# A change to a kernel

A Trainium2 kernel in Tile. Each change is traced through the code before it is run; then its result is given, and at the end why.

## The inputs

From the reference program:

~~~python
D_MODEL = 1024
BATCH = 1
SEQ = 256
DEPTH = 2
N_HEADS = 8
N_KV_HEADS = 2
HEAD_DIM = 64
Q_PER_KV = N_HEADS // N_KV_HEADS
ATTN_WIDTH = N_HEADS * HEAD_DIM
KV_WIDTH = N_KV_HEADS * HEAD_DIM
N_BRANCH = 3
CMP_LEN = 32
CMP_STRIDE = 16
CMP_HIDDEN = 128
SEL_LEN = 64
SEL_TOPK = 16
N_LOCAL_SEL = 2
WINDOW = 512
Q_BLOCK = 64
CONV_WIDTH = D_MODEL // 2
CONV_KERNEL = 31
MIX_WIDTH = ATTN_WIDTH + CONV_WIDTH
IN_WIDTH = ATTN_WIDTH + 6 * KV_WIDTH + N_HEADS * N_BRANCH + 2 * CONV_WIDTH
ROPE_THETA = 500000.0
ROPE_DIM = HEAD_DIM // 4
D_FF = 7 * D_MODEL // 2
N_EXPERTS = 8
TOP_K = 2
MOE_BLOCK = 128
EPS = 1e-6
kernel_name = "hybrid_nsa_conformer_moe"
_drawn_inputs = setup_inputs
def setup_inputs(seed: int = 0) -> dict:
    key = jax.random.key(seed)
    keys = list(jax.random.split(key, 32))
    def nrm(i, shape, scale):
        return scale * jax.random.normal(keys[i], shape, jnp.float32)
    n_dense = (DEPTH + 1) // 2
    n_moe = DEPTH // 2
    x = nrm(0, (BATCH, SEQ, D_MODEL), 1.0)
    offsets = jax.random.randint(keys[1], (BATCH, 1), 0, 2048, dtype=jnp.int32)
    positions = offsets + jnp.arange(SEQ, dtype=jnp.int32)[None, :]
    return {
        "x": x,
        "positions": positions,
        "attn_norm_g": 1.0 + nrm(2, (DEPTH, D_MODEL), 0.02),
        "ffn_norm_g": 1.0 + nrm(3, (DEPTH, D_MODEL), 0.02),
        "w_in": nrm(4, (DEPTH, D_MODEL, IN_WIDTH), D_MODEL ** -0.5),
        "w_out": nrm(5, (DEPTH, MIX_WIDTH, D_MODEL), MIX_WIDTH ** -0.5),
        "q_norm_g": 1.0 + nrm(6, (DEPTH, HEAD_DIM), 0.02),
        "k_norm_g": 1.0 + nrm(7, (DEPTH, N_BRANCH, HEAD_DIM), 0.02),
        "cmp_pos_k": nrm(8, (DEPTH, CMP_LEN, HEAD_DIM), 0.1),
        "cmp_w1_k": nrm(9, (DEPTH, CMP_LEN * HEAD_DIM, CMP_HIDDEN), (CMP_LEN * HEAD_DIM) ** -0.5),
        "cmp_w2_k": nrm(10, (DEPTH, CMP_HIDDEN, HEAD_DIM), CMP_HIDDEN ** -0.5),
        "cmp_pos_v": nrm(11, (DEPTH, CMP_LEN, HEAD_DIM), 0.1),
        "cmp_w1_v": nrm(12, (DEPTH, CMP_LEN * HEAD_DIM, CMP_HIDDEN), (CMP_LEN * HEAD_DIM) ** -0.5),
        "cmp_w2_v": nrm(13, (DEPTH, CMP_HIDDEN, HEAD_DIM), CMP_HIDDEN ** -0.5),
        "conv_w": nrm(14, (DEPTH, CONV_KERNEL, CONV_WIDTH), CONV_KERNEL ** -0.5),
        "conv_b": nrm(15, (DEPTH, CONV_WIDTH), 0.02),
        "conv_ln_g": 1.0 + nrm(16, (DEPTH, CONV_WIDTH), 0.02),
        "conv_ln_b": nrm(17, (DEPTH, CONV_WIDTH), 0.02),
        "ffn_w_gate": nrm(18, (n_dense, D_MODEL, D_FF), D_MODEL ** -0.5),
        "ffn_w_up": nrm(19, (n_dense, D_MODEL, D_FF), D_MODEL ** -0.5),
        "ffn_w_down": nrm(20, (n_dense, D_FF, D_MODEL), D_FF ** -0.5),
        "moe_router": nrm(21, (n_moe, D_MODEL, N_EXPERTS), D_MODEL ** -0.5),
        "moe_w_gate": nrm(22, (n_moe, N_EXPERTS, D_MODEL, D_FF), D_MODEL ** -0.5),
        "moe_w_up": nrm(23, (n_moe, N_EXPERTS, D_MODEL, D_FF), D_MODEL ** -0.5),
        "moe_w_down": nrm(24, (n_moe, N_EXPERTS, D_FF, D_MODEL), D_FF ** -0.5),
    }
def setup_inputs(seed=0):
    import zlib
    import numpy as np
    out = dict(_drawn_inputs(seed))
    spreads = {}
    factors = {'q_norm_g': 5.735, 'k_norm_g': 4.23, 'cmp_pos_k': 7.492, 'conv_ln_b': 3.154}
    for name, (base, spread) in spreads.items():
        noise = np.random.default_rng([zlib.crc32(name.encode()), seed]).standard_normal(out[name].shape)
        drawn = base * np.exp(spread * noise) if base else spread * noise
        out[name] = jnp.asarray(drawn.astype(out[name].dtype))
    for name, factor in factors.items():
        out[name] = (out[name] * factor).astype(out[name].dtype)
    return out
~~~

## The kernel

This version passes the check below. Parts that the changes do not touch are left out, as marked.

~~~python
import math
from contextlib import ExitStack
import numpy as np
import concourse.bass as bass
import concourse.tile as tile
from concourse import mybir
from concourse.bass import ds
from concourse._compat import with_exitstack
F32 = mybir.dt.float32
F32R = mybir.dt.float32r
I32 = mybir.dt.int32
BF16 = mybir.dt.bfloat16
# ... lines 13 to 29 left out
NE = 8
# ... lines 31 to 61 left out
def trunk(ctx: ExitStack, tc: tile.TileContext, x, positions, attn_norm_g, ffn_norm_g, w_in, w_out,
# ... lines 63 to 69 left out
    rawp = ctx.enter_context(tc.tile_pool(name="rawp", bufs=RAW))
    wp = ctx.enter_context(tc.tile_pool(name="wp", bufs=WB))
# ... lines 72 to 76 left out
    pacc = ctx.enter_context(tc.tile_pool(name="pacc", bufs=2, space=PSUM))
# ... lines 78 to 84 left out
        return pacc.tile([P, 2, 512], F32, name=name, tag="acc")
    def w_rows(w, k0, nk, c0, ncol):
        return w[k0 * P:(k0 + nk) * P, c0:c0 + ncol].rearrange("(k p) c -> p k c", p=P)
    def in_items(layer):
        w = w_in[layer]
        its = [(w_rows(w, 0, DK, 512, 256), DK, 256)]
# ... lines 91 to 96 left out
        parts = {"ph0": cmp1, "kv": rows(768), "uA": conv_in(0), "uB": conv_in(1), "kvc": its, "gt": []}
        its = rows(0)
        for name in dict.fromkeys(SEQ.split()):
            its += parts.get(name, [])
        return its + [(w_rows(w_out[layer], kk * 2, 2, 0, D), 2, D) for kk in range(4)]
    def mix_items(wg, wu, wd, fc):
        its = []
# ... lines 104 to 126 left out
    class Stream:
        def __init__(self):
            self.raws, self.parts, self.loaded, self.freed, self.split = {}, [], 0, 0, 0
# ... lines 130 to 133 left out
                r = rawp.tile([P, 2048], F32, name="raw").rearrange("p (a n) -> p a n", a=na)
# ... lines 135 to 147 left out
        def convert(self, upto):
            while self.split < min(upto, 2 * len(self.order[0])):
# ... lines 150 to 156 left out
                h = wp.tile([P, per, nn], F32R, name="wh", tag="wh")
# ... lines 158 to 160 left out
                self.parts += [(self.split, h[:, a], lo[:, a]) for a in range(per)]
# ... lines 162 to 164 left out
        def take(self, ahead=WB):
            if not self.parts:
                self.convert(self.split + 1)
            g, h, lo = self.parts.pop(0)
# ... lines 169 to 385 left out
    for layer in range(DEPTH):
        phase = ExitStack()
        act = phase.enter_context(tc.tile_pool(name="attn", bufs=1))
        sm = phase.enter_context(tc.tile_pool(name="attn_sm", bufs=2))
# ... lines 390 to 410 left out
        def q_head(k):
            ws.append(stream.take(0))
# ... lines 413 to 513 left out
        for pair in range(2):
            nd = NDT[pair]
            ng = nd + NPT[pair]
            vs.append([lambda c=c, j=j: tap_v(c, j) for j in range(nd) for c in (2 * pair, 2 * pair + 1)])
            ps.append([lambda pair=pair, j=j, nd=nd, ng=ng: tap_p(pair, j, j == nd, j == ng - 1)
                       for j in range(nd, ng)])
            gs.append([lambda c=c, j=j, ng=ng: tap_g(c, j, j == ng) for j in range(ng, CONV_K)
# ... lines 521 to 815 left out
        def out_mm(w, kf, b):
            if len(pout) == b:
                pout.append(acc_bank("pout"))
# ... lines 819 to 874 left out
        sm = phase.enter_context(tc.tile_pool(name="mixer_sm", bufs=2))
# ... lines 876 to 894 left out
        if layer % 2 == 0:
# ... lines 896 to 915 left out
            def ffn_in(fc, beside=None):
                banks = []
                for bank in (bank_a, bank_b):
# ... lines 919 to 927 left out
                    banks.append(pbk)
# ... lines 929 to 936 left out
            def ffn_first():
                pg = [bank_a("pgt") for _ in range(NB)]
                ws = []
                def head(k):
                    ws.append(stream.take(0))
# ... lines 942 to 949 left out
                for k in range(DK):
                    w = stream.take()
                    for b in range(NB):
                        token_mm(pu[b], w, b, k)
                        if k < 1:
                            sgs.append(sm.tile([P, 512], F32, name="sgt", tag="sg"))
# ... lines 956 to 1031 left out
        slot = act.tile([P, NB, NE], F32, name="slot")
        nc.vector.scalar_tensor_tensor(slot.rearrange("p b e -> p (b e)"), ppos[:, :2 * NE], 1.0,
                                       sel.rearrange("p b e -> p (b e)"), op0=ALU.add, op1=ALU.mult)
        nc.vector.tensor_scalar(slot, slot, 1.0, None, op0=ALU.subtract)
# ... lines 1036 to 1117 left out
        def moe_in(e, fc, beside):
# ... lines 1119 to 1122 left out
            for bank in (bank_a, bank_b):
                pg = bank("pg")
                for k in range(DK):
# ... lines 1126 to 1133 left out
                    if k % 4 == 1 and spread:
                        spread.pop(0)()
                if (e, fc) == (0, 0) and bank is bank_a:
                    slot_scale()
                pgu.append(pg)
            for j in range(2 if last else 1):
                fs = slice(j * 256, (j + 1) * 256) if last else slice(0, 512)
                nc.vector.scalar_tensor_tensor(sg[:, fs], pgu[1][:, fs], srs[e], sg[:, fs],
                                               op0=ALU.mult, op1=ALU.mult)
            return sg
        def moe_tr(e, fc, sg):
            fh = mx2.tile([P, 4, P], F32R, name="fh")
            fl = mx2.tile([P, 4, P], F32R, name="fl")
            if (e, fc) == (NE - 1, 6):
                for j in range(2):
                    pt = bank_a("pt").rearrange("p (k t) -> p k t", k=4)[:, :2]
                    for k in range(2):
                        nc.tensor.transpose(pt[:, k], sg[:, (2 * j + k) * P:(2 * j + k + 1) * P], ident)
                    evac_split(fh[:, 2 * j:2 * j + 2], fl[:, 2 * j:2 * j + 2], pt)
                    stream.more()
            else:
                transpose_split(sg, fh, fl, bank_a)
            hid[e, fc] = fh, fl
        def moe_out(e, fc, amid=None):
            fh, fl = hid.pop((e, fc))
            if fc == 0:
                pds[e] = [acc_bank("pd")[:, 0] for _ in range(2)] if e == NE - 1 else acc_bank("pd")
            pd = pds[e] if e == NE - 1 else [pds[e][:, n] for n in range(2)]
            def mm(w, k, n):
                ns = slice(n * 512, (n + 1) * 512)
                mm3(pd[n], fh[:, k], fl[:, k], w[0][:, ns], w[1][:, ns], fc == 0 and k == 0, fc == 6 and k == 3)
            if (e, fc) != (NE - 1, 6):
                for k in range(4):
                    w = stream.take()
                    if amid and k == 2:
                        amid()
                    for n in range(2):
                        mm(w, k, n)
                if fc == 6:
                    scaled(e, 0)
                    scaled(e, 1)
            else:
                ws = stream.take_group(4)
                for n in range(2):
                    for k in range(3):
                        mm(ws[k], k, n)
                for n in range(2):
                    mm(ws[3], 3, n)
                    scaled(e, n)
        ohTs, ys, pcs = {}, {}, {}
        def turn_one_hot(e):
            pt = bank_b("poh").rearrange("p (b t) -> p b t", b=4)
            for b in range(NB):
                nc.tensor.transpose(pt[:, b], ohs[e // 2].bitcast(F32)[:, b, e % 2], ident)
            ohTs[e] = sm.tile([P, NB, P], F32R, name="ohT")
            nc.scalar.copy(ohTs[e], pt[:, :NB])
        def scaled(e, n):
            if n == 0:
                ys[e] = [nsm.tile([P, D], F32R, name=name, tag="xn") for name in ("yh", "yl")]
            yh, yl = [y[:, n * 512:(n + 1) * 512] for y in ys[e]]
            pd = pds[e][n] if e == NE - 1 else pds[e][:, n]
            nc.scalar.activation(yh, pd, AF.Copy, scale=sgate[e])
            nc.vector.scalar_tensor_tensor(yl, pd, sgate[e], yh.bitcast(F32),
                                           op0=ALU.mult, op1=ALU.subtract)
        def combine(e, n, b):
            ns = slice(n * 512, (n + 1) * 512)
            yh, yl = [y[:, ns] for y in ys[e]]
            if e == NE - 1:
                pc = bank_b("pcomb")
            else:
                if (n, b) == (0, 0):
                    pcs[e] = acc_bank("pcomb")
                pc = pcs[e][:, b]
            nc.tensor.matmul(pc, ohTs[e][:, b], yh, start=True, stop=False)
            nc.tensor.matmul(pc, ohTs[e][:, b], yl, start=False, stop=True)
            nc.vector.tensor_tensor(xt[:, b, ns], xt[:, b, ns], pc, op=ALU.add)
            if e == NE - 1:
                nc.sync.dma_start(out[0, b * P:(b + 1) * P, ns], xt[:, b, ns])
        prev = None
        beside, spread = [], []
        parts = [(n, b) for n in range(2) for b in range(NB)]
# ... lines 1215 to 1221 stand in the diff
                if fc == 2 and e % 2 == 1 and e + 1 < NE:
                    beside += gather((e + 1) // 2, (bank_b, bank_b))
                if fc == 4 and (e == 0 or e % 2 == 1 and e + 1 < NE):
                    beside += slot_values((e + 1) // 2)
                if fc == 5:
                    beside += [lambda e=e: turn_one_hot(e)]
                if down_first(layer, NE - 1 - e, fc):
                    moe_out(*prev)
                    sg = moe_in(e, fc, beside)
                    moe_tr(e, fc, sg)
                else:
                    sg = moe_in(e, fc, beside)
                    if prev is not None:
                        moe_out(*prev, lambda: moe_tr(e, fc, sg))
                    else:
                        beside += [lambda: None, lambda e=e, fc=fc, sg=sg: moe_tr(e, fc, sg)]
                run_side(2)
                prev = e, fc
        moe_out(*prev)
        for n, b in parts:
            combine(NE - 1, n, b)
        manual.close()
        n_over = nc.values_load(ostat_i[0:1, 3:4], min_val=0, max_val=3)
        def raw_tile(src, shape):
            r = rawp.tile([P, 2048], F32, name="raw").rearrange("p (a n) -> p a n", a=shape[0])
            nc.sync.dma_start(r, src)
            return r
        with tc.For_i(0, n_over) as j:
            e = nc.values_load(ostat_i[0:1, ds(j, 1)], engines=[mybir.EngineType.SP], min_val=0, max_val=NE - 1)
            io = sm.tile([P, P], F32, name="io", tag="gt", bufs=1)
            nc.vector.tensor_scalar(io, iot, float(P), None, op0=ALU.add)
            og = sm.tile([P, NB, 2], F32, name="og")
            nc.vector.tensor_copy(og[:, :, 0], ogate[:, :, ds(j, 1)].rearrange("p b o -> p (b o)"))
            nc.vector.tensor_copy(og[:, :, 1], rs)
            o2h = sm.tile([P, NB, 2, P], F32R, name="o2h", tag="oh")[:, :, 0]
            for b in range(NB):
                nc.vector.tensor_scalar(o2h[:, b], io, oslot[:, b, ds(j, 1)], None, op0=ALU.is_equal)
            o2f = o2h.bitcast(F32)
            pog = bank_b("pog")
            pot = bank_a("pot").rearrange("p (b t) -> p b t", b=4)
            for b in range(NB):
                nc.tensor.matmul(pog[:, :2], o2f[:, b], og[:, b], start=(b == 0), stop=(b == NB - 1))
                nc.tensor.transpose(pot[:, b], o2f[:, b], ident)
            og2 = sm.tile([P, 2], F32, name="og2")
            nc.vector.tensor_copy(og2, pog[:, :2])
            oT = sm.tile([P, NB, P], F32, name="oT", tag="ohT")
            nc.vector.tensor_copy(oT, pot[:, :NB])
            xo = act2.tile([P, DK, P], F32, name="xo", tag="actH")
            for k in range(0, DK, 4):
                px = bank_b("px").rearrange("p (k s) -> p k s", k=4)
                for kk in range(4):
                    for m, src in enumerate((hH, hL)):
                        for b in range(NB):
                            nc.tensor.matmul(px[:, kk], src[:, b, (k + kk) * P:(k + kk + 1) * P], o2h[:, b],
                                             start=(m == 0 and b == 0), stop=(m == 1 and b == NB - 1))
                nc.vector.tensor_tensor(xo[:, k:k + 4], px, gT[:, k:k + 4, None].to_broadcast([P, 4, P]), op=ALU.mult)
            pd = acc_bank("pd")
            for fc in range(7):
                pgu = []
                for w in (moe_w_gate, moe_w_up):
                    pg = (bank_a if w is moe_w_gate else bank_b)("pg")
                    for kk in range(2):
                        wr = raw_tile(w[i][ds(e, 1), kk * 512:(kk + 1) * 512, fc * 512:(fc + 1) * 512]
                                         .rearrange("o (k p) c -> p (o k) c", p=P), (4, 512))
                        for k in range(4):
                            kf = kk * 4 + k
                            nc.tensor.matmul(pg, xo[:, kf], wr[:, k], start=(kf == 0), stop=(kf == DK - 1))
                    pgu.append(pg)
                sg = sm.tile([P, 512], F32, name="sgm", bufs=2)
                nc.scalar.activation(sg, pgu[0], AF.Silu, scale=og2[:, 1:2])
                nc.vector.scalar_tensor_tensor(sg, pgu[1], og2[:, 1:2], sg, op0=ALU.mult, op1=ALU.mult)
                pt = bank_a("pt").rearrange("p (k t) -> p k t", k=4)
                for k in range(4):
                    nc.tensor.transpose(pt[:, k], sg[:, k * P:(k + 1) * P], ident)
                fo = mx2.tile([P, 4, P], F32, name="fo", tag="fh")
                nc.vector.tensor_copy(fo, pt)
                for kk in range(2):
                    wr = raw_tile(moe_w_down[i][ds(e, 1), fc * 512 + kk * 256:fc * 512 + kk * 256 + 256]
                                     .rearrange("o (k p) c -> p (o k) c", p=P), (2, D))
                    for k in range(2):
# ... lines 1302 to 1318 left out
def kernel(**inputs):
# ... lines 1320 to 1326 left out
    for name in _INS:
        a = _np.ascontiguousarray(inputs[name])
        arrays[f"in_{name}_dram"] = a
        args.append(nc.dram_tensor(f"in_{name}_dram", a.shape, _mybir.dt.from_np(a.dtype), kind="ExternalInput").ap())
    for i, (shape, dtype) in enumerate(_OUTS):
        dt = _mybir.dt.from_np(_np.dtype(dtype))
        args.append(nc.dram_tensor(f"out_{i}_dram", shape, dt, kind="ExternalOutput").ap())
# ... lines 1334 to 1337 left out
~~~

## The check

Each version is built for the chip and then run in the instruction-level simulator with its race detector on. The run must end, and the outputs must be finite and agree with the reference within bounds. A version can fail by a data race, a semaphore race, a deadlock, NaN or inf, wrong values, a read of memory that it has not written, or a refusal by the build. The simulator fills memory that was never written with NaN and refuses most reads of bytes that still belong to an earlier tile. Tile gives a tile its slot at its first write; tiles of one tag take their slots in the order in which the code first writes them, while other ready work may be reordered; a deadlock over slots is found when the kernel is built.

## Change 1, to the kernel above

~~~diff
--- before.py
+++ after.py
@@ -1215,7 +1215,7 @@
         for e in range(NE):
             for fc in range(7):
                 if fc == 1 and e:
-                    spread += [lambda e=e, n=n, b=b: combine(e - 1, n, b) for n, b in parts]
+                    spread += [f for n, b in parts for f in (lambda: None, lambda e=e, n=n, b=b: combine(e - 1, n, b))]
                 if fc == 1 and e % 2 == 1 and e + 1 < NE:
                     one_hot(e + 1)
                     one_hot(e + 2)
~~~

### Trace

1. The diff has one hunk, at `if fc == 1 and e`. The list added to `spread` grows from four `combine(e - 1, n, b)` closures to eight entries, with `lambda: None` before each combine. It touches the moments at which `combine` runs, and through it tag "acc" in `pacc` (`bufs=2`), `ohTs`, `ys`, `xt`. Shapes and indices inside `combine` are unchanged.

2. Closure binding. The comprehension runs `for n, b in parts for f in (lambda: None, lambda e=e, n=n, b=b: ...)`. The defaults bind e, n and b when each tuple is built, so each entry keeps its own values. Order is none, (0,0), none, (0,1), none, (1,0), none, (1,1), with NB = 256/128 = 2.

3. Rate of consumption. `moe_in` has `for bank in (bank_a, bank_b)`, then `for k in range(DK)` with DK = 1024/128 = 8, and `if k % 4 == 1 and spread: spread.pop(0)()`. The pops fall at k = 1 and 5 of each bank, four per call. Lines 1126 to 1133 are left out; the printed pops are the ones counted.
   Before: all four combines of e-1 ran inside `moe_in(e, 1)`.
   After: `moe_in(e, 1)` runs none, (0,0), none, (0,1). `moe_in(e, 2)` runs none, (1,0), none, (1,1).

4. Does any combine get lost? The list is refilled only at fc == 1 and is empty after fc == 2, so for e = 1, 4 and 7 every combine is still called once. No addition into `xt` is missing, and `combine(NE - 1, n, b)` after the loop still comes last.

5. Do `ohTs` and `ys` survive the extra step? `turn_one_hot(e)` is queued at fc == 5 and `scaled(e, ...)` runs after `moe_out(e, 6)`, in iteration (e+1, 0). The next writers in the printed lines come at fc == 5 and in iteration (e+2, 0). Moving the n = 1 half to fc == 2 stays ahead of both.

6. Slots of "acc". `return pacc.tile([P, 2, 512], F32, name=name, tag="acc")` gives 4 KiB per partition, two banks; two slots make four banks.
   Middle trip, e = 4: `pds[3]` is last read by `scaled(3, 0)` and `scaled(3, 1)` in iteration (4,0). In (4,1), combine (0,0) takes `pcs[3] = acc_bank("pcomb")`. If `moe_out(4, 0)` follows `moe_in(4, 1)`, `pds[4]` takes the slot of `pds[3]`. `pcs[3]` now lives until fc == 2, but two tiles fit in two slots. This trip closes.

7. Last trip, e = 7. At fc == 0 of the down product, `pds[e] = [acc_bank("pd")[:, 0] for _ in range(2)] if e == NE - 1`: two tiles, hence both slots. `moe_out(7, 0)` is called in iteration (7,1), as `prev` is then (7,0).
   Before: without `down_first`, `moe_in(7, 1)` had run all four combines of expert 6, so `pcs[6]` had no further accessor and both slots came free.
   After: only combine(6, 0, 0) and (6, 0, 1) precede. The call `moe_out(7, 0, ...)` writes pd[0] into the slot of `pds[6]`; pd[1] then needs the slot of `pcs[6]`.

8. Who releases `pcs[6]`? Its remaining accessors are combine(6, 1, 0) and (6, 1, 1), which write and read `pcs[e][:, b]` again. They come in `moe_in(7, 2)`, after all of `moe_out(7, 0)`. The first pd[1] matmul is at k = 0, n = 1 and waits for a release that later TensorE instructions must bring. MATMULs start and complete in program order, as the Trainium skill's TensorE page states, so a matmul emitted in code order blocks those combines for ever.

9. Can `down_first` alter this? Its body is left out. If it were true at (7,1), `moe_out(7, 0)` would take both slots even before `pcs[6]` is first written, and those pd tiles live until `scaled(7, n)`; the wait would be no shorter.

10. Could the combines be hoisted? Their data (`ohTs[6]`, `ys[6]`, `xt`) is ready and they write no new tile, so a scheduler free to pass the blocked matmul could run them first. The section sits inside something closed by `manual.close()`, whose opening is left out, so whether order is fixed there is not shown.

11. Weighing: closures, totals and lifetimes outside "acc" hold. The one fault is a slot cycle at expert 7: pd[1] needs the slot of `pcs[6]`, whose release lies behind it on TensorE. Hoisting is the only escape. The forecast is a deadlock found at build.

Verdict before the run: it deadlocks (chance of passing: 22 in 100).

### Result

The version deadlocked.

~~~text
DeadlockException: Deadlock detected!
Tile pd_13599 (needed by I-13607, InstMatmult from kernel.py::226) is waiting for a slot of tag 'acc' of pool 'pacc' (bufs=2); all of that tag's slots are held by pcomb_13532, pd_13598.
Tile wh_13612 (needed by I-13614, InstTensorCopy from kernel.py::159) is waiting for a slot of tag 'wh' (without tag= or offset=, a tile's tag is its name) of pool 'wp' (bufs=4); all of that tag's slots are held by wh_13562, wh_13572, wh_13587, wh_13600.
Tile raw_13641 (needed by I-13642, InstDMACopy from kernel.py::139) is waiting for a slot of tag 'raw' (without tag= or offset=, a tile's tag is its name) of pool 'rawp' (bufs=9); all of that tag's slots are held by raw_13404, raw_13426, raw_13449, raw_13480, raw_13510, raw_13536, raw_13560, raw_13585, raw_13610.
If the tiles on a line above must be live at the same time, raise bufs= for their tag or give some of them another tag.
  line 1334, in kernel: with _tile.TileContext(nc) as tc:
~~~

## Trying a fix

Steps 7 and 8 found it: the holders `pcomb_13532` and `pd_13598` are `pcs[6]` and the first `pd` of expert 7, and `pd_13599` is its second. The repair must finish expert 6's combines before `moe_out(7, 0)`; other experts can keep the wider spacing.

~~~diff
--- before.py
+++ after.py
@@ -1216,5 +1216,6 @@
             for fc in range(7):
                 if fc == 1 and e:
-                    spread += [f for n, b in parts for f in (lambda: None, lambda e=e, n=n, b=b: combine(e - 1, n, b))]
+                    spread += [f for n, b in parts
+                               for f in (lambda: None, lambda e=e, n=n, b=b: combine(e - 1, n, b))[e == NE - 1:]]
                 if fc == 1 and e % 2 == 1 and e + 1 < NE:
                     one_hot(e + 1)
~~~

For e = 7 the slice drops the empty entries, so four pops in `moe_in(7, 1)` run all four combines and `pcs[6]` frees its slot before both `pd` tiles are written. Experts 1 to 6 keep eight entries and need one `pd` plus one `pcomb`, which fit two slots. A fault that the build deadlock hid, such as a lifetime in left-out side work, remains possible but looks unlikely. Chance of passing: 91 in 100.

The patched version passed the check.

The pass confirms that one `pcomb` and one `pd` fit for experts 1 to 6 and that the cycle is gone; the patched version was not run on a chip. The patch cures the fault for the check and gives up the idle entries at e = 7. "must finish expert 6's combines before `moe_out(7, 0)`" is too strong: giving them `bank_b`, as expert 7's have, is another place to mend, not tried.

## Why change 1 failed

A slot returns only after the last accessor of its tile, so a multi-part tile holds it until its last part; message and code both show this. Before the change, the four pops of `moe_in(7, 1)` ran all four combines of expert 6, and their slot was free by the time the last expert asked for its two.

On a chip. The build stops while the instructions are being ordered, so no program exists and nothing reaches a chip.

The trace in hindsight. Steps 7 and 8 decided it and hold, and so do the counts of step 3.

Step 10's open doubt, whether ready combines could be hoisted past the blocked matmul, is settled for this build: they were not. Step 9 rested on the left-out `down_first`; the message agrees with `moe_in` coming first at (7, 1), since the pcomb tile already held its slot.

To carry over. When a change delays the last use of a tile, count the live tiles of its tag on the trips with a special case, here the last expert's two pd tiles, and not only on a middle trip.
